# A change to a kernel

A Trainium2 kernel in raw Bass. Each change is traced through the code before it is run; then its result is given, and at the end why.

## The inputs

From the reference program:

~~~python
D_MODEL = 1024
BATCH = 1
SEQ = 512
DEPTH = 2
N_EVEN = (DEPTH + 1) // 2
N_ODD = DEPTH // 2
A_HEADS = 8
A_HEAD_DIM = 64
IDX_HEADS = 4
IDX_DIM = 64
TOPK_MAX = 256
Q_BLOCK = 128
B_HEADS = 4
B_DK = 64
B_DV = 128
GLA_RANK = 16
GLA_TAU = 16.0
GLA_CHUNK = 64
C_WIDTH = D_MODEL
CONV_WIDTH = 31
REL_BUCKETS = 32
REL_MAX_EXACT = 16
REL_MAX_DIST = 128
EPS = 1e-6
A_W = A_HEADS * A_HEAD_DIM
B_KW = B_HEADS * B_DK
B_VW = B_HEADS * B_DV
EVEN_SPLIT = [A_W, A_W, A_W, A_W,
              IDX_HEADS * IDX_DIM, IDX_DIM, IDX_HEADS,
              B_KW, B_KW, B_VW, B_VW, GLA_RANK]
EVEN_COLS = int(sum(EVEN_SPLIT))
ODD_SPLIT = [C_WIDTH, C_WIDTH, C_WIDTH]
ODD_COLS = int(sum(ODD_SPLIT))
MIX_W = A_W + B_VW
kernel_name = "hybrid_dsa_gla_conformer_block"
_drawn_inputs = setup_inputs
def setup_inputs(seed: int = 0) -> dict:
    key = jax.random.key(seed)
    ks = jax.random.split(key, 20)
    f32 = jnp.float32
    nrm = lambda k, shape, s: jax.random.normal(k, shape, f32) * s
    return {
        "x": nrm(ks[0], (BATCH, SEQ, D_MODEL), 1.0),
        "rel_bias": nrm(ks[1], (REL_BUCKETS, A_HEADS), 0.5),
        "norm_even": 1.0 + nrm(ks[2], (N_EVEN, D_MODEL), 0.02),
        "w_in_even": nrm(ks[3], (N_EVEN, D_MODEL, EVEN_COLS), D_MODEL ** -0.5),
        "w_gla_lr": nrm(ks[4], (N_EVEN, GLA_RANK, B_KW), GLA_RANK ** -0.5),
        "b_gla_lr": nrm(ks[5], (N_EVEN, B_KW), 0.1),
        "gla_norm": 1.0 + nrm(ks[6], (N_EVEN, B_DV), 0.02),
        "w_out_even": nrm(ks[7], (N_EVEN, MIX_W, D_MODEL), MIX_W ** -0.5),
        "norm_odd": 1.0 + nrm(ks[8], (N_ODD, D_MODEL), 0.02),
        "w_in_odd": nrm(ks[9], (N_ODD, D_MODEL, ODD_COLS), D_MODEL ** -0.5),
        "conv_w": nrm(ks[10], (N_ODD, CONV_WIDTH, C_WIDTH), CONV_WIDTH ** -0.5),
        "conv_b": nrm(ks[11], (N_ODD, C_WIDTH), 0.02),
        "conv_ln_g": 1.0 + nrm(ks[12], (N_ODD, C_WIDTH), 0.02),
        "conv_ln_b": nrm(ks[13], (N_ODD, C_WIDTH), 0.02),
        "w_out_odd": nrm(ks[14], (N_ODD, C_WIDTH, D_MODEL), C_WIDTH ** -0.5),
        "norm_f": 1.0 + nrm(ks[15], (D_MODEL,), 0.02),
    }
def setup_inputs(seed=0):
    import zlib
    import numpy as np
    out = dict(_drawn_inputs(seed))
    spreads = {}
    factors = {'norm_even': 2.949,
     'b_gla_lr': 2.97,
     'gla_norm': 6.568,
     'norm_odd': 6.336,
     'conv_b': 4.409,
     'conv_ln_g': 7.643,
     'conv_ln_b': 8.0,
     'norm_f': 2.864}
    for name, (base, spread) in spreads.items():
        noise = np.random.default_rng([zlib.crc32(name.encode()), seed]).standard_normal(out[name].shape)
        drawn = base * np.exp(spread * noise) if base else spread * noise
        out[name] = __import__('jax').numpy.asarray(drawn.astype(out[name].dtype))
    for name, factor in factors.items():
        out[name] = (out[name] * factor).astype(out[name].dtype)
    return out
~~~

## The kernel

This version passes the check below. Parts that the changes do not touch are left out, as marked.

~~~python
from contextlib import ExitStack
import concourse.bass as bass
from concourse import mybir
F32 = mybir.dt.float32
F32R = mybir.dt.float32r
BF16 = mybir.dt.bfloat16
I32 = mybir.dt.int32
U8 = mybir.dt.uint8
ALU = mybir.AluOpType
ACT = mybir.ActivationFunctionType
AX = mybir.AxisListType
P = 128
D = 1024
S = 512
KC = D // P
TB = S // P
EPS = 1e-6
AH, AD = 8, 64
IH, ID = 4, 64
BH, DK, DV = 4, 64, 128
RANK = 16
TAU = 16.0
TOPK = min(256, S // 4)
# ... lines 24 to 26 left out
NEG = -1.0e30
HIDDEN = -2.0e38
TAKEN = -3.0e38
C_QA, C_KA, C_VA, C_GA = 0, 512, 1024, 1536
C_QI = 2048
C_KI = C_QI + IH * ID
C_WI = C_KI + ID
C_QB = C_WI + IH
C_KB = C_QB + BH * DK
# ... lines 36 to 41 stand in the diff
    first = {}
    for d in range(S):
        if d < MAXEX:
            b = d
        else:
            b = min(NB - 1, MAXEX + int(math.log(d / MAXEX) / math.log(MAXD / MAXEX) * (NB - MAXEX) + 1e-6))
        first.setdefault(b, d)
    return [first[b] for b in range(NB)]
def plan_slots():
    a = lambda m, c: ("a", (0,), [(0, m, c, 256)])
# ... lines 52 to 58 stand in the diff
    s += b("e", C_VA, up) + b("e", C_GB, up) + b("e", C_GA, up)
    s += b("oe", 0, B_FIRST) + b("oe", 512, B_FIRST)
    vg = lambda c: ("a", (0,), [(0, "o", c * P, P), (P, "o", D + c * P, P)])
    gate = lambda n: a("o", 2 * D + n * 256)
# ... lines 63 to 65 left out
def hybrid_trunk(nc, x, rel_bias, norm_even, w_in_even, w_gla_lr, b_gla_lr, gla_norm, w_out_even,
# ... lines 67 to 69 left out
    WSRC = {"e": w_in_even[0], "oe": w_out_even[0], "o": w_in_odd[0], "oo": w_out_odd[0]}
    S_VB, S_QA, S_KA, S_VA, S_GB, S_GA, S_OE, S_ODD, S_OO = 4, 6, 8, 10, 12, 14, 16, 20, 32
    FIRST, evac_by = {}, []
    CHUNK, GATE = {}, {}
    for j, (kind, ks, pieces) in enumerate(SLOTS):
        if kind == "a":
            FIRST[j] = len(evac_by)
            if S_ODD <= j < S_OO:
                c0 = pieces[0][2]
                if c0 < D:
                    CHUNK[j] = c0 // P
                    evac_by += ["val", "act"]
                else:
# ... lines 83 to 89 stand in the diff
    def evacs_through(g, who):
        return sum(1 for e in evac_by[:g + 1] if e == who)
    raw_full, n_in = {}, [0, 0]
    for j, (_, ks, pieces) in enumerate(SLOTS):
# ... lines 94 to 96 left out
    with ctx:
        def sb(name, shape, dt=F32):
            return ctx.enter_context(nc.sbuf_tensor(name, shape, dt))
        def sem(name):
            return ctx.enter_context(nc.semaphore(name))
        w_raw = [sb(f"w_raw{i}", [P, 2048]) for i in range(2)]
        w_hi = [sb(f"w_hi{i}", [P, 2048], F32R) for i in range(3)]
        w_lo = [sb(f"w_lo{i}", [P, 2048], F32R) for i in range(3)]
        hT_hi = sb("hT_hi", [P, KC, S], F32R)
        hT_lo = sb("hT_lo", [P, KC, S], F32R)
        r_x = sb("r_x", [P, 4096])
        r_oa = sb("r_oa", [P, 2048])
        r_ob = sb("r_ob", [P, 2048])
        r_qa = sb("r_qa", [P, 2048])
        r_ka = sb("r_ka", [P, 2048])
        r_va = sb("r_va", [P, 2048])
        r_vb = sb("r_vb", [P, 2048])
        r_qkb = sb("r_qkb", [P, 2048])
        r_g = sb("r_g", [P, 4096])
        r_att = sb("r_att", [P, 2048])
        neg_mask = sb("neg_mask", [P, 1280], BF16)
        ident = sb("ident", [P, P])
        ident_bf = sb("ident_bf", [P, P], BF16)
        ones = sb("ones", [P, P])
        level_mask = sb("level_mask", [P, 6, P], U8)
        NROW = CW + 5
        pvec = sb("pvec", [P, KC, NROW])
# ... lines 124 to 131 stand in the diff
        ln_var = sb("ln_var", [P, TB])
        rstd = sb("rstd", [P, 16])
        minus_half = sb("minus_half", [P, 16])
        top8 = sb("top8", [P, 3, 8])
        row_max = sb("row_max", [P, TB * AH])
        neg_max = sb("neg_max", [P, TB * AH])
        row_sum = sb("row_sum", [P, TB * AH])
        row_inv = sb("row_inv", [P, TB * AH])
        chunk_decay = sb("chunk_decay", [P, 2, TB])
        state = sb("state", [P, TB, 2 * DV])
        x_t = r_x[:].rearrange("p (t d) -> p t d", t=TB)
        bias_tab = r_x[:].rearrange("p (h u) -> p h u", h=AH)
# ... lines 144 to 154 left out
        kiT = r_qa[:, 1024:1536]
        relu_b = [r_ka[:, 512 * i:512 * i + 512] for i in range(4)]
        score = {tb: r_va[:, o:o + P * (tb + 1)] for tb, o in ((1, 0), (2, 256), (3, 640))}
        MASK_AT = (0, 128, 384, 768)
# ... lines 159 to 170 left out
        bias_rev = r_vb[0:AH, 1024:1664]
# ... lines 172 to 192 left out
        bank = [ctx.enter_context(nc.psum_tensor(f"bank{i}", [P, 512], F32)) for i in range(8)]
        x_in = [sem(f"x_in{t}") for t in range(TB)]
        params_in = sem("params_in")
        rel_in = sem("rel_in")
        raw_in = [sem(f"raw_in{i}") for i in range(2)]
        table_in = sem("table_in")
# ... lines 199 to 203 left out
        hi_ready = sem("hi_ready")
        lo_ready = sem("lo_ready")
# ... lines 206 to 209 left out
        normed = sem("normed")
        params_T = sem("params_T")
        pvec_ready = sem("pvec_ready")
        rev_ready = sem("rev_ready")
        xor_ready = sem("xor_ready")
        hT_in_bank = sem("hT_in_bank")
        hT_hi_ready = sem("hT_hi_ready")
        hT_ready = sem("hT_ready")
        half_used = sem("half_used")
# ... lines 219 to 224 stand in the diff
        z_added = sem("z_added")
        softplus = sem("softplus")
        bsum_ready = sem("bsum_ready")
# ... lines 228 to 232 left out
        mask_ready = sem("mask_ready")
# ... lines 234 to 265 left out
        topk_step = sem("topk_step")
# ... lines 267 to 281 left out
        ITEM_NO = {it: n for n, it in enumerate(ITEMS)}
        FILLS = ["k0", "k1"] + [(lv, h) for lv in LEVELS for h in range(BH)] + [(0, h) for h in range(BH)]
        OB_FILLS = [f"ob{t}{par}" for t in range(TB) for par in range(2)]
        FILLS += ["kv0", "kv1", "kv2"] + OB_FILLS
        FILL_NO = {f: n for n, f in enumerate(FILLS)}
        FILL_AT = {}
        for s_, its in ITEM_STEP.items():
            for half, it in enumerate(its):
                FILL_AT[(s_, half if len(its) == 2 else 1)] = ["k0", "k1"] if it == "k" else [(it, h) for h in range(BH)]
        FILL_AT[(11, 0)] = [(0, h) for h in range(BH)] + ["kv0", "kv1", "kv2"]
        FILL_AT[(11, 1)] = OB_FILLS
        LAST_FILL = {"k": FILL_NO["k1"], **{lv: FILL_NO[(lv, BH - 1)] for lv in LEVELS}}
        NSTEP = TB * AH
# ... lines 295 to 305 stand in the diff
            x_rows = x[0].rearrange("(t p) d -> t p d", p=P)
            sp.dma_start(x_t[:, 0, :], x_rows[0]).then_inc(x_in[0], 16)
            sp.dma_start(param_rows[0:CW, :], conv_w[0]).then_inc(params_in, 16)
            for r, v in ((ROW_NE, norm_even), (ROW_NO, norm_odd), (ROW_CB, conv_b), (ROW_LG, conv_ln_g),
                         (ROW_LB, conv_ln_b)):
# ... lines 311 to 317 stand in the diff
                kind, ks, pieces = SLOTS[j]
                if j >= 2:
                    sp.wait_ge(lo_ready, j - 1)
                for at, m, c0, n in pieces:
                    if kind == "a":
                        dst = w_raw[j % 2][:].rearrange("p (k n) -> p k n", k=KC)[:, :, at:at + n]
                        src = WSRC[m].rearrange("(k p) n -> p k n", p=P)[:, :, c0:c0 + n]
                    else:
                        dst = w_raw[j % 2][:].rearrange("p (k n) -> p k n", k=4)
                        src = WSRC[m].rearrange("(k p) n -> p k n", p=P)[:, ks[0]:ks[0] + 4, c0:c0 + n]
                    sp.dma_start(dst, src).then_inc(raw_in[j % 2], 16)
            load(0)
# ... lines 330 to 342 stand in the diff
                if j == S_ODD + 4:
                    sp.wait_ge(group_done, FIRST[S_ODD])
                    sp.dma_start(nf_row, norm_f.rearrange("(a n) -> a n", a=1).to_broadcast([P, D])).then_inc(nf_in, 16)
                load(j)
            out_rows = out[0].rearrange("(t p) d -> t p d", p=P)
            for t in range(TB):
                for half in range(2):
                    cols = slice(512 * half, 512 * half + 512)
                    sp.wait_ge(y_ready, 2 * t + half + 1)
                    sp.dma_start(out_rows[t][:, cols], x_t[:, t, cols]).then_inc(out_done, 16)
            sp.wait_ge(out_done, 16 * 2 * TB)
        @block.gpsimd
        def _(pool):
# ... lines 356 to 360 left out
            def affine(dst, src, op, fill, step, mult):
                return nc.gpsimd.affine_select(out=dst, in_=src, compare_op=op, fill=fill, base=0,
                                               pattern=[[step, P]], channel_multiplier=mult)
            link(nc.gpsimd.memset(ident[:], 0.0))
            link(affine(ident[:], ident[:], ALU.not_equal, 1.0, -1, 1))
# ... lines 366 to 370 left out
            link(nc.gpsimd.memset(neg_mask[:, 0:P], 0.0))
            affine(neg_mask[:, 0:P], neg_mask[:, 0:P], ALU.is_ge, NEG, -1, 1).then_inc(pool_const, 1)
# ... lines 373 to 377 left out
                                        ALU.pow).then_inc(done, 1)
            def split_lo(j):
                pool.wait_ge(hi_ready, j + 1)
# ... lines 381 to 396 stand in the diff
            nc.gpsimd.memset(r_att[:], 0.0).then_inc(att_zero, 1)
            def diff(it):
                n = ITEM_NO[it]
# ... lines 400 to 426 left out
            for s_ in range(NS):
                if s_ + 2 < NS:
                    split_lo(s_ + 2)
                if s_ == 2:
                    for n, tb in enumerate((1, 2, 3)):
                        pool.wait_ge(score_step, IH * (n + 1))
                        diag = score[tb][:, P * tb:P * tb + P]
                        affine(diag, diag, ALU.is_ge, HIDDEN, -1, 1).then_inc(causal_ready, 1)
# ... lines 435 to 446 left out
                if s_ == S_OO - 1:
# ... lines 448 to 452 left out
                    for c in range(KC):
                        pool.wait_ge(hT_hi_ready, 3 * KC + c + 1)
                        nc.gpsimd.tensor_tensor(hT_lo[:, c, :], m_f32[c % 4], hT_hi[:, c, :].bitcast(F32),
# ... lines 456 to 459 left out
        def _(act):
# ... lines 461 to 464 left out
                act.wait_ge(act_chain, chain[0])
            def split_hi(j):
                act.wait_ge(raw_in[j % 2], raw_full[j])
# ... lines 468 to 474 stand in the diff
            def hT_high(rnd, order, bank_of, scale):
                for n, c in enumerate(order):
                    act.wait_ge(hT_in_bank, KC * rnd + n + 1)
                    nc.scalar.activation(hT_hi[:, c, :], bank[bank_of(n)][:], ACT.Copy,
                                         scale=scale(c)).then_inc(hT_hi_ready, 1)
            def empty(g, dst, rows=P, scale=1.0, func=ACT.Copy):
                act.wait_ge(group_done, g + 1)
                nc.scalar.activation(dst, bank[g % 4][0:rows, :], func, scale=scale).then_inc(act_emptied, 1)
# ... lines 483 to 489 left out
            hT_high(0, range(KC), lambda n: n, lambda c: pvec[:, c, ROW_NE:ROW_NE + 1])
# ... lines 491 to 495 left out
            def soft(n):
# ... lines 497 to 499 left out
                w = P * (n // AH + 1)
                nc.scalar.activation(prob[n % 2][:, 0:w], logit[n % 2][:, 0:w], ACT.Exp, bias=neg_max[:, n:n + 1],
                                     accum_out=row_sum[:, n:n + 1]).then_inc(prob_ready, 1)
            for s_ in range(S_OE):
                if s_ + 2 < NS:
                    split_hi(s_ + 2)
                g = FIRST[s_]
                if s_ == 0:
# ... lines 508 to 515 stand in the diff
                    nc.scalar.activation(wi[:], bank[6][:, 0:TB * (RANK + IH)].rearrange(
                        "p (t c) -> p t c", t=TB)[:, :, RANK:], ACT.Copy,
                        scale=ID ** -0.5 * IH ** -0.5).then_inc(wi_ready, 1)
                    n = 0
                    for tb in (1, 2, 3):
                        for h in range(IH):
# ... lines 522 to 525 left out
                            nc.scalar.activation(relu_b[n % 4][:, 0:w], bank[4 + n % 2][:, 0:w],
                                                 ACT.Relu).then_inc(relu_ready, 1)
                            n += 1
                    empty(g + 1, qbT[:, S:], scale=DK ** -0.5)
# ... lines 530 to 533 left out
                elif s_ == 3:
                    empty(g, kbT[:, 0:S])
                    empty(g + 1, kbT[:, S:])
                    act.wait_ge(bsum_ready, 1)
                    nc.scalar.activation(q_dec, bsum, ACT.Exp, scale=1.0 / TAU).then_inc(exp_ready, 1)
                elif s_ == S_VB + 1:
                    act.wait_ge(table_in, 16 * AH)
# ... lines 541 to 544 left out
                elif S_QA <= s_ < S_VA:
                    its = ITEM_STEP.get(s_ + 1, [])
                    c = 2 * (s_ - S_QA) if s_ < S_KA else 2 * (s_ - S_KA)
                    if s_ == S_KA:
                        act.wait_ge(score_step, 3 * IH)
# ... lines 550 to 557 left out
                elif s_ == S_VA + 1:
                    act.wait_ge(mask_ready, 3)
                    for t in range(TB):
                        empty(g + t, va[:, t, :])
# ... lines 562 to 567 left out
                elif s_ >= ATT_S0:
                    for u in range(TB):
                        n0 = AH * (s_ - ATT_S0) + 2 * u
# ... lines 571 to 574 left out
                        if s_ == S_GB + 1:
                            if u == 0:
                                act.wait_ge(fill_done, len(FILLS))
                            empty(g + u, gate_b[:, u, :])
                        if s_ == S_GA + 1 and u < TB - 1:
                            empty(g + u, gate_a[:, u, :])
                    if s_ == S_GB + 1:
                        act.wait_ge(act_emptied, evacs_through(FIRST[S_GB] + 3, "act"))
                        nc.scalar.activation(r_vb[:], r_vb[:], ACT.Silu).then_inc(gates_silu, 1)
            act.wait_ge(act_emptied, evacs_through(FIRST[S_GA] + 2, "act"))
# ... lines 585 to 591 stand in the diff
                        act.wait_ge(dve_emptied, base + TB * half + t + 1)
                        n = TB * half + t
                        if n0 + n:
                            act.wait_ge(half_squares, n0 + n)
                        nc.scalar.activation(sq_junk[:, 0:512], x_t[:, t, 512 * half:512 * half + 512], ACT.Square,
                                             accum_out=half_sq[:, n:n + 1]).then_inc(half_squares, 1)
            for s_ in range(S_OE, S_ODD):
# ... lines 599 to 601 left out
            hT_high(2, range(KC), lambda n: 4 + n % 4, lambda c: pvec[:, c, ROW_NO:ROW_NO + 1])
            def products(c):
                act.wait_ge(u_ready, c + 1)
                for k in range(POOL_TAPS):
                    tap = PE_TAPS + k
                    src = upad[c % 3][:, tap:tap + S]
                    if k == 0:
                        if c >= 3:
                            act.wait_ge(conv_done, c - 2)
                        nc.scalar.activation(pool_acc[c % 3], src, ACT.Identity, scale=pvec[:, c, tap:tap + 1],
# ... lines 612 to 624 left out
            for s_ in range(S_ODD, S_OO):
                split_hi(s_ + 2)
                g = FIRST[s_]
                if s_ in CHUNK:
# ... lines 629 to 636 left out
                    act.wait_ge(group_done, g + 2)
                    nc.scalar.activation(sgl[c % 2], bank[(g + 1) % 4][:], ACT.Sigmoid).then_inc(act_emptied, 1)
# ... lines 639 to 647 left out
            act.wait_ge(act_emptied, evacs_through(FIRST[S_OO] - 1, "act"))
            nc.scalar.activation(r_qa[:], r_qa[:], ACT.Silu).then_inc(gates_silu, 1)
            nc.scalar.activation(r_ka[:], r_ka[:], ACT.Silu).then_inc(gates_silu, 1)
            for c in range(KC):
# ... lines 652 to 654 left out
                if c >= 1:
                    act.wait_ge(m_ready, c)
                    nc.scalar.activation(hT_hi[:, c - 1, :], m_f32[(c - 1) % 4], ACT.Copy).then_inc(hT_hi_ready, 1)
            act.wait_ge(m_ready, KC)
            nc.scalar.activation(hT_hi[:, KC - 1, :], m_f32[(KC - 1) % 4], ACT.Copy).then_inc(hT_hi_ready, 1)
# ... lines 660 to 663 left out
        def _(dve):
# ... lines 665 to 669 left out
            def scale_rows(t, count):
                dve.wait_ge(rstd_ready, count)
                nc.vector.tensor_scalar(oa[:, t, :], x_t[:, t, 0:512], rstd[:, t:t + 1], None, ALU.mult)
                nc.vector.tensor_scalar(ob[:, t, :], x_t[:, t, 512:], rstd[:, t:t + 1], None,
                                        ALU.mult).then_inc(normed, 1)
            def row_variance(t, n0):
# ... lines 676 to 678 left out
                nc.vector.scalar_tensor_tensor(out=stat[:, t:t + 1], in0=half_sq[:, TB + t:TB + t + 1], scalar=1.0 / D,
                                               in1=stat[:, t:t + 1], op0=ALU.mult, op1=ALU.add).then_inc(var_ready, 1)
            def hT_low(rnd, order, bank_of, scale):
                for n, c in enumerate(order):
                    dve.wait_ge(hT_hi_ready, KC * rnd + n + 1)
                    nc.vector.scalar_tensor_tensor(
                        out=hT_lo[:, c, :], in0=bank[bank_of(n)][:], scalar=scale(c),
                        in1=hT_hi[:, c, :].bitcast(F32), op0=ALU.mult, op1=ALU.subtract).then_inc(hT_ready, 1)
# ... lines 687 to 689 left out
            nc.vector.tensor_copy(pb3[:, 0:3], bank[1][:, 0:3]).then_inc(pvec_ready, 1)
# ... lines 691 to 706 left out
            nc.vector.memset(bias_rev[:, S:S + P], 0.0).then_inc(rev_ready, 1)
# ... lines 708 to 713 left out
            nc.vector.tensor_copy(level_mask[:, 5, :], ident[:]).then_inc(masks_ready, 1)
            for i in range(2):
                dve.wait_ge(z_done, i + 1)
                nc.vector.tensor_scalar(lin[0][:, S * i:S * i + S], bank[7][:], pb3[:, i:i + 1], None,
# ... lines 718 to 720 left out
            for tb in (1, 2, 3):
                w = P * (tb + 1)
                for h in range(IH):
                    dve.wait_ge(relu_ready, n + 1)
                    if h == 0:
                        ins = nc.vector.tensor_scalar(score[tb], relu_b[n % 4][:, 0:w], wi[:, tb, 0:1], None, ALU.mult)
                    else:
                        dve.wait_ge(score_step, n)
                        ins = nc.vector.scalar_tensor_tensor(out=score[tb], in0=relu_b[n % 4][:, 0:w],
                                                             scalar=wi[:, tb, h:h + 1], in1=score[tb],
                                                             op0=ALU.mult, op1=ALU.add)
# ... lines 732 to 735 left out
                                                op1=ALU.subtract))
            for b in range(8):
                ins = nc.vector.tensor_tensor_scan(bsum[:, P * b:P * b + P], ones[:], lin[2][:, P * b:P * b + P],
# ... lines 739 to 746 stand in the diff
                            dve.wait_ge(topk_step, n - 2)
                        if step == 0:
                            ins = nc.vector.max(top8[:, tb - 1, :], score[tb])
                        else:
# ... lines 751 to 761 stand in the diff
            def operand(it):
                n = ITEM_NO[it]
                dve.wait_ge(exp_ready, n + 2)
                v = lin[n % 4]
                if it == "k":
                    nc.vector.tensor_tensor(v, v, kbT, ALU.mult).then_inc(operand_ready, 1)
                    return
                vv, kv, qv = (a.rearrange("p (b c) -> p b c", c=2 * it) for a in (v, kbT, qbT))
                nc.vector.tensor_tensor(vv[:, :, 0:it], vv[:, :, 0:it], kv[:, :, 0:it], ALU.mult)
                nc.vector.tensor_tensor(vv[:, :, it:], vv[:, :, it:], qv[:, :, it:],
                                        ALU.mult).then_inc(operand_ready, 1)
            def empty_fill(f):
                n = FILL_NO[f]
                b = bank[4 + n % 4]
# ... lines 776 to 798 left out
                if f[:2] == "kv":
# ... lines 800 to 803 left out
                    for i in range(2):
                        ins = nc.vector.scalar_tensor_tensor(
                            out=state[:, t + 1, DV * i:DV * i + DV], in0=state[:, t, DV * i:DV * i + DV],
                            scalar=chunk_decay[:, i, t:t + 1], in1=b[:, DV * i:DV * i + DV], op0=ALU.mult, op1=ALU.add)
# ... lines 808 to 810 left out
                nc.vector.tensor_copy(ob[:, t, :].rearrange("p (i r e) -> p i r e", i=2, r=2)[:, :, par, :],
                                      b[:, 0:2 * DV].rearrange("p (i e) -> p i e", i=2)).then_inc(fill_emptied, 1)
            operand("k")
# ... lines 814 to 825 stand in the diff
                dve.wait_ge(ob_squared, t + 1)
                nc.vector.tensor_reduce(stat[:, 4 * t:4 * t + 4], sq_b[t % 2].rearrange("p (h e) -> p h e", h=BH),
                                        AX.X, ALU.add).then_inc(ob_summed, 1)
            def logits(n):
                tb, h = divmod(n, AH)
# ... lines 831 to 834 left out
                nc.vector.tensor_tensor_reduce(out=logit[n % 2][:, 0:w], in0=bank[4 + n % 2][:, 0:w],
                                               in1=bias_tab[:, h, S - w:S], scale=1.0, scalar=-3.0e38, op0=ALU.add,
                                               op1=ALU.max, accum_out=row_max[:, n:n + 1]).then_inc(logit_ready, 1)
                dve.wait_ge(logit_ready, n + 1)
                nc.vector.tensor_scalar(neg_max[:, n:n + 1], row_max[:, n:n + 1], -1.0, None,
                                        ALU.mult).then_inc(max_ready, 1)
            def empty_oa(tb):
                dve.wait_ge(pv_done, AH * (tb + 1))
                link(nc.vector.reciprocal(row_inv[:, AH * tb:AH * tb + AH], row_sum[:, AH * tb:AH * tb + AH]))
                inv = row_inv[:, AH * tb:AH * tb + AH].unsqueeze(2).to_broadcast([P, AH, AD])
                nc.vector.tensor_tensor(oa[:, tb, :].rearrange("p (h d) -> p h d", h=AH),
                                        bank[7][:].rearrange("p (h d) -> p h d", h=AH), inv,
                                        ALU.mult).then_inc(oa_emptied, 1)
            dve.wait_ge(table_in, 16 * AH)
            logits(0)
            for n in range(NSTEP):
                if n + 1 < NSTEP:
                    logits(n + 1)
                w = P * (n // AH + 1)
# ... lines 854 to 856 left out
                nc.vector.tensor_copy(probT[n % 2][:, 0:w], bank[6][:, 0:w]).then_inc(probT_ready, 1)
                if n % AH == 0 and n:
                    empty_oa(n // AH - 1)
                if n == 2:
                    dve.wait_ge(ob_summed, TB)
                    nc.vector.tensor_scalar(stat[:], stat[:], 1.0 / DV, EPS, ALU.mult, ALU.add).then_inc(ob_var, 1)
                if n == 20:
                    dve.wait_ge(gates_silu, 1)
                    nc.vector.tensor_tensor(r_ob[:], r_ob[:], r_vb[:], ALU.mult).then_inc(mixed_b, 1)
                if n == 6:
                    dve.wait_ge(ob_rstd, 1)
                    g16 = r_ob[:].rearrange("p (g e) -> p g e", e=DV)
                    link(nc.vector.tensor_tensor(g16, g16, rstd[:].unsqueeze(2).to_broadcast([P, 16, DV]), ALU.mult))
            dve.wait_ge(gates_silu, 2)
            dve.wait_ge(oa_emptied, TB - 1)
            nc.vector.tensor_tensor(oa[:, 0:TB - 1, :], oa[:, 0:TB - 1, :], gate_a[:, 0:TB - 1, :],
                                    ALU.mult).then_inc(mixed_a, 1)
            empty_oa(TB - 1)
            dve.wait_ge(oa_emptied, TB)
# ... lines 876 to 882 stand in the diff
                        g = FIRST[s0 + 2 * half] + t
# ... lines 884 to 894 stand in the diff
            for i in range(3):
                ins = nc.vector.memset(upad[i][:, 0:CW - 1], 0.0)
            link(ins)
            chunk_slots = sorted(CHUNK, key=lambda j: CHUNK[j])
            def glu(c):
                g = FIRST[chunk_slots[c]]
                dve.wait_ge(act_emptied, evacs_through(g + 1, "act"))
                nc.vector.tensor_tensor(upad[c % 3][:, CW - 1:PADW], bank[g % 4][:], sgl[c % 2],
                                        ALU.mult).then_inc(u_ready, 1)
            FIRST_TAP = PE_TAPS + POOL_TAPS
            taps = list(range(FIRST_TAP, CW))
# ... lines 906 to 908 left out
            def tap(c, i):
                acc = bank[4 + c % 3][:]
# ... lines 911 to 915 left out
                nc.vector.scalar_tensor_tensor(
                    out=acc if i < len(taps) - 1 else conv_y(c), in0=upad[c % 3][:, k:k + S],
                    scalar=pvec[:, c, k:k + 1], in1=acc, op0=ALU.mult,
# ... lines 919 to 932 left out
            for c in range(KC):
                nc.vector.scalar_tensor_tensor(out=conv_y(c), in0=bank[7][:], scalar=-1.0 / D, in1=conv_y(c),
                                               op0=ALU.mult, op1=ALU.add).then_inc(centred, 1)
            dve.wait_ge(lnvar_done, 1)
            nc.vector.tensor_scalar(ln_var[:], bank[4][:, 0:TB], 1.0 / D, EPS, ALU.mult, ALU.add).then_inc(lnvar_ready, 1)
# ... lines 938 to 944 left out
            for c in range(KC + 1):
                if c < KC:
                    nc.vector.tensor_tensor(conv_y(c), conv_y(c), bank[5][:], ALU.mult).then_inc(scaled, 1)
                if c >= 1:
# ... lines 949 to 951 left out
                    nc.vector.tensor_tensor(m_f32[(c - 1) % 4], conv_y(c - 1), gate_s(c - 1), ALU.mult).then_inc(m_ready, 1)
            dve.wait_ge(nf_in, 16)
            def final_rows(t):
                dve.wait_ge(rstd_ready, 2 * TB + t + 1)
                for half in range(2):
                    cols = slice(512 * half, 512 * half + 512)
                    nc.vector.scalar_tensor_tensor(out=x_t[:, t, cols], in0=x_t[:, t, cols], scalar=rstd[:, t:t + 1],
                                                   in1=nf_row[:, cols], op0=ALU.mult, op1=ALU.mult).then_inc(y_ready, 1)
            residual(S_OO, lambda t: row_variance(t, 2 * TB), final_rows)
        @block.tensor
        def _(pe):
            pe.wait_ge(pool_chain, 2)
            pe.wait_ge(params_in, 16 * 9)
# ... lines 965 to 968 left out
            nc.tensor.transpose(bank[1][:, 0:3], small_rows[:], ident[0:3, 0:3]).then_inc(params_T, 1)
            def transpose_rows(rnd, order, ready, bank_of, reuse):
                for first in (0, 4):
                    for t in range(TB):
                        for n in range(first, first + 4):
                            ready(n, t)
                            if t == 0 and n >= 4 and reuse:
                                pe.wait_ge(hT_ready, KC * rnd + n - 3)
                            ins = nc.tensor.transpose(bank[bank_of(n)][:, P * t:P * t + P], hx(t, order[n]), ident[:])
                            if t == TB - 1:
                                ins.then_inc(hT_in_bank, 1)
            pe.wait_ge(pvec_ready, 2)
            transpose_rows(0, range(KC), lambda n, t: pe.wait_ge(normed, t + 1), lambda n: n, False)
            def bank_free(g):
# ... lines 983 to 985 left out
                if evac_by[g - 4] == "act":
                    pe.wait_ge(act_emptied, evacs_through(g - 4, "act"))
                elif evac_by[g - 4] == "val":
                    pe.wait_ge(u_ready, evacs_through(g - 4, "val"))
                else:
# ... lines 991 to 1008 stand in the diff
                ks = SLOTS[j][1]
                first, final = j % 2 == 0, j % 2 == 1
                if first and part[0] == 0:
                    bank_free(g)
                wh = w_hi[j % 3][:].rearrange("p (k n) -> p k n", k=4)
                wl = w_lo[j % 3][:].rearrange("p (k n) -> p k n", k=4)
                for i in range(*part):
                    k = ks[i]
                    if hT_round is not None:
                        pe.wait_ge(hT_ready, KC * hT_round + (i if first else 4 + i) + 1)
                    for q, (h, w) in enumerate(((hT_hi, wh), (hT_hi, wl), (hT_lo, wh))):
                        ins = nc.tensor.matmul(bank[g % 4][:], h[:, k, P * t:P * t + P], w[:, i, :],
                                               start=(first and i == 0 and q == 0), stop=(final and i == 3 and q == 2))
                if part[1] == 4:
                    if final:
# ... lines 1024 to 1044 stand in the diff
                    if n >= 2:
                        pe.wait_ge(relu_ready, n - 1)
                    p0 = 64 * (h % 2)
                    nc.tensor.matmul(bank[4 + n % 2][:, 0:P * (tb + 1)], qiT[p0:p0 + 64, h // 2, P * tb:P * tb + P],
                                     kiT[p0:p0 + 64, 0:P * (tb + 1)], start=True, stop=True).then_inc(idx_done, 1)
# ... lines 1050 to 1056 stand in the diff
                n = FILL_NO[f]
                b = bank[4 + n % 4]
                if n >= 4:
                    pe.wait_ge(fill_emptied, n - 3)
                if f in ("k0", "k1"):
# ... lines 1062 to 1066 left out
                    for a, t in enumerate((0, 1) if f == "k0" else (2,)):
                        for i in range(2):
                            ins = nc.tensor.transpose(b[:, 256 * a + P * i:256 * a + P * i + P],
                                                      lin[0][:, S * i + P * t:S * i + P * t + P], ident[:])
                    ins.then_inc(fill_done, 1)
                    return
                if isinstance(f, tuple):
# ... lines 1074 to 1076 left out
                    p0, at = 64 * (h % 2), S * (h // 2)
# ... lines 1078 to 1095 left out
                pe.wait_ge(fill_emptied, FILL_NO[(0, BH - 1)] + 1)
# ... lines 1097 to 1109 left out
            def qk(n):
                tb, h = divmod(n, AH)
                w, p0 = P * (tb + 1), 64 * (h % 2)
                if n == 0:
                    pe.wait_ge(fill_emptied, len(FILLS))
                    pe.wait_ge(act_emptied, evacs_through(FIRST[S_VA] - 1, "act"))
# ... lines 1116 to 1120 left out
                if tb and h == 0:
                    pe.wait_ge(mask_ready, tb)
# ... lines 1123 to 1132 left out
            def pv(n):
                tb, h = divmod(n, AH)
                pe.wait_ge(probT_ready, n + 1)
                if n == 0:
                    pe.wait_ge(act_emptied, evacs_through(FIRST[S_VA] + 3, "act"))
# ... lines 1138 to 1143 left out
            for s_ in range(3, S_OE):
                slot_ready(s_)
                if SLOTS[s_][0] == "a":
                    for half in range(2):
                        group_a(s_, half)
                        fills(s_, half)
                elif s_ < ATT_S0:
                    for half in range(2):
                        unit_b(s_, 2 * half)
                        unit_b(s_, 2 * half + 1)
                        fills(s_, half)
                    if s_ == ATT_S0 - 1:
                        qk(0)
                else:
                    for t in range(TB):
                        for half in range(2):
                            n = AH * (s_ - ATT_S0) + 2 * t + half
                            if n + 1 < NSTEP:
                                qk(n + 1)
                            unit_b(s_, t, part=(2 * half, 2 * half + 2))
# ... lines 1164 to 1167 left out
            pe.wait_ge(act_emptied, evacs_through(FIRST[S_OE] - 1, "act"))
            pe.wait_ge(mixed_b, 1)
            def rows_mixed(n, t):
                if n >= 4:
# ... lines 1172 to 1178 stand in the diff
                    unit_b(s_, t, hT_round=1 if s_ < S_OE + 2 and t == 0 else None)
            transpose_rows(2, range(KC), lambda n, t: pe.wait_ge(normed, TB + t + 1), lambda n: 4 + n % 4, True)
            def pe_taps(c):
# ... lines 1182 to 1185 left out
                for k in range(PE_TAPS):
                    ins = nc.tensor.matmul(bank[4 + c % 3][:], tap_diag[c % 2][k], upad[c % 3][:, k:k + S],
                                           start=(k == 0), stop=(k == PE_TAPS - 1))
                ins.then_inc(taps_done, 1)
            def ln_sum(c):
                pe.wait_ge(conv_done, c + 1)
                ins = nc.tensor.matmul(bank[7][:], ones[:], conv_y(c), start=(c == 0), stop=(c == KC - 1))
                if c == KC - 1:
                    ins.then_inc(mean_done, 1)
            for s_ in range(S_ODD, S_OO):
                slot_ready(s_)
                group_a(s_, 0, hT_round=2 if s_ == S_ODD else None)
# ... lines 1198 to 1239 left out
~~~

## The check

Each version is built for the chip and then run in the instruction-level simulator with its race detector on. The run must end, and the outputs must be finite and agree with the reference within bounds. A version can fail by a data race, a semaphore race, a deadlock, NaN or inf, wrong values, a read of memory that it has not written, or a refusal by the build. The simulator fills memory that was never written with NaN and refuses most reads of bytes that still belong to an earlier tile. The race detector takes semaphore waits and drains, with what follows from them, as order. Queue order serves between TensorE's matmuls and transposes, except in the row-tile case below; on another engine it does not order a compute instruction's write after an earlier compute instruction's read, whatever the distance. It also counts as data races, when nothing orders them, two engines on one PSUM bank and 32-partition quadrant, reads included; two matmuls from different row tiles of one tiling mode into one bank and quadrant; and two Pool instructions in which different Q7 cores both read or both write the same 16 partitions, the cores being counted from each operand's start partition. A wait on an engine's compute instruction covers its earlier compute instructions. Most reads of SBUF or PSUM bytes last written under another tensor's name are refused, padding included.

## Change 1, to the kernel above

~~~diff
--- before.py
+++ after.py
@@ -36,6 +36,7 @@
 C_VB = C_KB + BH * DK
 C_GB = C_VB + BH * DV
 C_LR = C_GB + BH * DV
+M_KI = ID + RANK + IH
 B_FIRST = (4, 5, 6, 7, 0, 1, 2, 3)
 def bucket_starts():
     import math
@@ -52,7 +53,7 @@
     b = lambda m, c, ks: [("b", ks[0:4], [(0, m, c, 512)]), ("b", ks[4:8], [(0, m, c, 512)])]
     up = tuple(range(KC))
     s = [a("e", C_QI),
-         ("a", (0,), [(0, "e", C_KI, ID), (ID, "e", C_KI, ID), (128, "e", C_LR, RANK), (144, "e", C_WI, IH)]),
+         ("a", (0,), [(0, "e", C_KI, ID), (ID, "e", C_LR, RANK), (ID + RANK, "e", C_WI, IH)]),
          a("e", C_QB), a("e", C_KB)]
     s += b("e", C_VB, up)
     s += [a("e", C_QA), a("e", C_QA + 256), a("e", C_KA), a("e", C_KA + 256)]
@@ -83,7 +84,7 @@
                     GATE[j] = (c0 - 2 * D) // P
                     evac_by += ["act", "act"]
             else:
-                evac_by += ["act", "act"]
+                evac_by += ["act"] if j == 1 else ["act", "act"]
         elif j % 2 == 0:
             FIRST[j] = FIRST[j + 1] = len(evac_by)
             evac_by += ["residual" if j >= S_OE else "act"] * TB
@@ -124,8 +125,8 @@
         pb3 = sb("pb3", [P, 4])
         small_rows = sb("small_rows", [3, P])
         rel_rows = sb("rel_rows", [AH, NB])
-        w_lr = sb("w_lr", [RANK, BH * DK])
-        lwT = sb("lwT", [RANK + IH, S])
+        w_lr = sb("w_lr", [ID + RANK, BH * DK])
+        lwT = sb("lwT", [M_KI, S])
         wi = sb("wi", [P, TB, IH])
         stat = sb("stat", [P, 16])
         half_sq = sb("half_sq", [P, 2 * TB])
@@ -219,6 +220,8 @@
         group_done = sem("group_done")
         act_emptied = sem("act_emptied")
         dve_emptied = sem("dve_emptied")
+        ki_ready = sem("ki_ready")
+        ki_twice = sem("ki_twice")
         wi_T = sem("wi_T")
         wi_ready = sem("wi_ready")
         z_done = sem("z_done")
@@ -295,11 +298,13 @@
         ATT_S0 = S_GB
         def wait_slot_used(eng, j):
             if SLOTS[j][0] == "a":
-                eng.wait_ge(group_done, FIRST[j] + 2)
+                eng.wait_ge(group_done, FIRST[j] + (1 if j == 1 else 2))
             elif j % 2:
                 eng.wait_ge(group_done, FIRST[j] + TB)
             else:
                 eng.wait_ge(half_used, sum(1 for i in range(0, j + 1, 2) if SLOTS[i][0] == "b"))
+        def mixed_bank(n):
+            return (FIRST[S_OE] + n) % 4 if n < 4 else n
         block = ctx.enter_context(nc.Block())
         @block.sync
         def _(sp):
@@ -311,7 +316,7 @@
                 sp.dma_start(param_rows[r:r + 1, :], v).then_inc(params_in, 16)
             sp.dma_start(small_rows[0:2, :], b_gla_lr[0].rearrange("(a n) -> a n", a=2)).then_inc(params_in, 16)
             sp.dma_start(small_rows[2:3, :], gla_norm).then_inc(params_in, 16)
-            sp.dma_start(w_lr[:], w_gla_lr[0]).then_inc(params_in, 16)
+            sp.dma_start(w_lr[ID:ID + RANK, :], w_gla_lr[0]).then_inc(params_in, 16)
             for t in range(1, TB):
                 sp.dma_start(x_t[:, t, :], x_rows[t]).then_inc(x_in[t], 16)
             def load(j):
@@ -330,13 +335,17 @@
             sp.dma_start(rel_rows[:], rel_bias.rearrange("b h -> h b"),
                          allow_slow_non_contiguous=True).then_inc(rel_in, 16)
             load(1)
-            sp.wait_ge(rev_ready, 1)
-            sp.wait_ge(normed, TB)
-            for h in range(AH):
-                row = bias_rev[h:h + 1, 127:127 + S]
-                src = bass.AP(row.tensor, row.offset, [list(row.ap[0]), [-1, P], [1, S]])
-                sp.dma_start(bias_tab[:, h, :], src).then_inc(table_in, 16)
             for j in range(2, NS):
+                if j == 3:
+                    sp.wait_ge(rev_ready, 1)
+                    sp.wait_ge(normed, TB)
+                    for h in range(AH):
+                        row = bias_rev[h:h + 1, 127:127 + S]
+                        src = bass.AP(row.tensor, row.offset, [list(row.ap[0]), [-1, P], [1, S]])
+                        sp.dma_start(bias_tab[:, h, :], src).then_inc(table_in, 16)
+                if j == 4:
+                    sp.wait_ge(ki_ready, 1)
+                    sp.dma_start(kiT[ID:2 * ID, :], kiT[0:ID, :]).then_inc(ki_twice, 16)
                 if j == S_OE + 2:
                     sp.wait_ge(logit_ready, NSTEP)
                     sp.dma_start(x_t, x[0].rearrange("(t p) d -> p t d", p=P)).then_inc(x_again, 16)
@@ -381,16 +390,16 @@
                 if j >= 3:
                     wait_slot_used(pool, j - 3)
                 if j == 1:
-                    v = lambda t: t[:].rearrange("p (k n) -> p k n", k=KC)[:, :, 0:148]
+                    v = lambda t: t[:].rearrange("p (k n) -> p k n", k=KC)[:, :, 0:M_KI]
                 else:
                     v = lambda t: t[:]
                 nc.gpsimd.tensor_tensor(v(w_lo[j % 3]), v(w_raw[j % 2]), v(w_hi[j % 3]).bitcast(F32),
                                         ALU.subtract).then_inc(lo_ready, 1)
             for t in range(TB):
                 rsqrt(t, t + 1, var_ready, t + 1, rstd_ready)
+            split_lo(0)
             pool.wait_ge(xor_ready, 1)
             affine(ixor_up, ixor, ALU.is_gt, 0.0, 1, -1).then_inc(pool_const, 1)
-            split_lo(0)
             split_lo(1)
             pool.wait_ge(params_T, 2)
             pool.wait_ge(squares, TB)
@@ -468,7 +477,7 @@
                 if j >= 3:
                     wait_slot_used(act, j - 3)
                 if j == 1:
-                    v = lambda t: t[:].rearrange("p (k n) -> p k n", k=KC)[:, :, 0:148]
+                    v = lambda t: t[:].rearrange("p (k n) -> p k n", k=KC)[:, :, 0:M_KI]
                 else:
                     v = lambda t: t[:]
                 nc.scalar.activation(v(w_hi[j % 3]), v(w_raw[j % 2]), ACT.Copy).then_inc(hi_ready, 1)
@@ -508,8 +517,9 @@
                     empty(g, qiT[:, 0, :])
                     empty(g + 1, qiT[:, 1, :])
                 elif s_ == 1:
-                    empty(g, kiT)
-                    empty(g + 1, lwT[:], rows=RANK + IH)
+                    act.wait_ge(group_done, g + 1)
+                    nc.scalar.activation(kiT[0:ID, :], bank[g % 4][0:ID, :], ACT.Copy).then_inc(ki_ready, 1)
+                    nc.scalar.activation(lwT[ID:M_KI, :], bank[g % 4][ID:M_KI, :], ACT.Copy).then_inc(act_emptied, 1)
                 elif s_ == 2:
                     empty(g, qbT[:, 0:S], scale=DK ** -0.5)
                     act.wait_ge(wi_T, 1)
@@ -585,7 +595,7 @@
             nc.scalar.activation(gate_a[:, 0:TB - 1, :], gate_a[:, 0:TB - 1, :], ACT.Silu).then_inc(gates_silu, 1)
             empty(FIRST[S_GA] + TB - 1, gate_a[:, TB - 1, :], func=ACT.Silu)
             wait_slot_used(act, S_OE - 1)
-            hT_high(1, B_FIRST, lambda n: n, lambda c: 1.0 if c < 4 else pb3[:, 2:3])
+            hT_high(1, B_FIRST, mixed_bank, lambda c: 1.0 if c < 4 else pb3[:, 2:3])
             def row_squares(base, n0):
                 for half in range(2):
                     for t in range(TB):
@@ -739,8 +749,8 @@
                                                    0.0, ALU.mult, ALU.add)
             ins.then_inc(bsum_ready, 1)
             dve.wait_ge(causal_ready, 3)
-            n = 0
-            for r in range(TOPK // 8):
+            def topk_round(r):
+                n = 6 * r
                 for step in range(2):
                     for tb in (1, 2, 3):
                         if n >= 3:
@@ -751,11 +761,16 @@
                             ins = nc.vector.match_replace(score[tb], top8[:, tb - 1, :], score[tb], TAKEN)
                         ins.then_inc(topk_step, 1)
                         n += 1
-            dve.wait_ge(topk_step, n)
-            for tb in (1, 2, 3):
-                w = P * (tb + 1)
-                nc.vector.tensor_scalar(neg_mask[:, MASK_AT[tb]:MASK_AT[tb] + w], score[tb],
-                                        0.5 * (HIDDEN + TAKEN), NEG, ALU.is_gt, ALU.mult).then_inc(mask_ready, 1)
+            def topk_masks():
+                dve.wait_ge(topk_step, 6 * ROUNDS)
+                for tb in (1, 2, 3):
+                    w = P * (tb + 1)
+                    nc.vector.tensor_scalar(neg_mask[:, MASK_AT[tb]:MASK_AT[tb] + w], score[tb],
+                                            0.5 * (HIDDEN + TAKEN), NEG, ALU.is_gt, ALU.mult).then_inc(mask_ready, 1)
+            ROUNDS = TOPK // 8
+            EARLY_ROUNDS = ROUNDS - 8
+            for r in range(EARLY_ROUNDS):
+                topk_round(r)
             dve.wait_ge(exp_ready, 1)
             link(nc.vector.tensor_copy(chunk_decay[:], q_dec.rearrange("p (i t c) -> p i t c", i=2, c=P)[:, :, :, P - 1]))
             nc.vector.tensor_tensor(q_dec, q_dec, qbT, ALU.mult).then_inc(operand_ready, 1)
@@ -814,12 +829,19 @@
             operand(64)
             for f in ("k0", "k1"):
                 empty_fill(f)
+            late = EARLY_ROUNDS
             for s_ in range(7, 11):
                 for it in ITEM_STEP[s_]:
                     for h in range(BH):
                         empty_fill((it, h))
+                    if late < ROUNDS:
+                        topk_round(late)
+                        late += 1
                 for it in ITEM_STEP.get(s_ + 1, []):
                     operand(it)
+            for r in range(late, ROUNDS):
+                topk_round(r)
+            topk_masks()
             for f in FILLS[FILL_NO[(0, 0)]:]:
                 empty_fill(f)
             for t in range(TB):
@@ -876,7 +898,7 @@
             dve.wait_ge(act_emptied, evacs_through(FIRST[S_GA] + TB - 1, "act"))
             nc.vector.tensor_tensor(oa[:, TB - 1, :], oa[:, TB - 1, :], gate_a[:, TB - 1, :],
                                     ALU.mult).then_inc(mixed_a, 1)
-            hT_low(1, B_FIRST, lambda n: n, lambda c: 1.0 if c < 4 else pb3[:, 2:3])
+            hT_low(1, B_FIRST, mixed_bank, lambda c: 1.0 if c < 4 else pb3[:, 2:3])
             def residual(s0, variance, scaled_rows):
                 for half in range(2):
                     for t in range(TB):
@@ -884,11 +906,9 @@
                         dve.wait_ge(group_done, g + 1)
                         xs = x_t[:, t, 512 * half:512 * half + 512]
                         nc.vector.tensor_tensor(xs, bank[g % 4][:], xs, ALU.add).then_inc(dve_emptied, 1)
-                        if half and t:
-                            variance(t - 1)
-                            scaled_rows(t - 1)
-                variance(TB - 1)
-                scaled_rows(TB - 1)
+                        if half:
+                            variance(t)
+                            scaled_rows(t)
             dve.wait_ge(x_again, 16)
             residual(S_OE, lambda t: row_variance(t, 0), lambda t: scale_rows(t, TB + t + 1))
             hT_low(2, range(KC), lambda n: 4 + n % 4, lambda c: pvec[:, c, ROW_NO:ROW_NO + 1])
@@ -991,18 +1011,27 @@
                     pe.wait_ge(dve_emptied, evacs_through(g - 4, "residual"))
             def slot_ready(j):
                 pe.wait_ge(lo_ready, j + 1)
-            def group_a(j, i, hT_round=None):
+            def group_a(j, i, hT_round=None, between=None):
                 g = FIRST[j] + i
                 bank_free(g)
-                m = 128 if j != 1 or i == 0 else RANK + IH
+                m = M_KI if j == 1 else P
                 wh = w_hi[j % 3][:].rearrange("p (k n) -> p k n", k=KC)
                 wl = w_lo[j % 3][:].rearrange("p (k n) -> p k n", k=KC)
-                for k in range(KC):
-                    if hT_round is not None:
+                passes = ((wh, hT_hi), (wh, hT_lo), (wl, hT_hi))
+                if j == 0 and i == 0:
+                    order = [(k, q) for k in range(KC) for q in (0, 1)] + [(k, 2) for k in range(KC)]
+                else:
+                    order = [(k, q) for k in range(KC) for q in range(3)]
+                for n, (k, q) in enumerate(order):
+                    if hT_round is not None and q == 0:
                         pe.wait_ge(hT_ready, KC * hT_round + k + 1)
-                    for q, (w, h) in enumerate(((wh, hT_hi), (wh, hT_lo), (wl, hT_hi))):
-                        ins = nc.tensor.matmul(bank[g % 4][0:m, :], w[:, k, P * i:P * i + m], h[:, k, :],
-                                               start=(k == 0 and q == 0), stop=(k == KC - 1 and q == 2))
+                    if j == 0 and i == 0 and (k, q) == (0, 2):
+                        pe.wait_ge(lo_ready, 1)
+                    if between is not None and n == 3 * KC // 2:
+                        between()
+                    w, h = passes[q]
+                    ins = nc.tensor.matmul(bank[g % 4][0:m, :], w[:, k, P * i:P * i + m], h[:, k, :],
+                                           start=(n == 0), stop=(n == 3 * KC - 1))
                 ins.then_inc(group_done, 1)
             def unit_b(j, t, part=(0, 4), hT_round=None):
                 g = FIRST[j] + t
@@ -1024,21 +1053,22 @@
                         ins.then_inc(group_done, 1)
                     elif t == TB - 1:
                         ins.then_inc(half_used, 1)
-            slot_ready(0)
+            pe.wait_ge(hi_ready, 1)
             group_a(0, 0, hT_round=0)
             group_a(0, 1)
             slot_ready(1)
             group_a(1, 0)
-            group_a(1, 1)
             slot_ready(2)
             group_a(2, 0)
-            pe.wait_ge(act_emptied, 4)
+            pe.wait_ge(act_emptied, 3)
             pe.wait_ge(hT_ready, KC)
             for t in range(TB):
-                ins = nc.tensor.transpose(bank[6][:, (RANK + IH) * t:(RANK + IH) * (t + 1)], lwT[:, P * t:P * t + P],
-                                          ident[0:RANK + IH, 0:RANK + IH])
+                ins = nc.tensor.transpose(bank[6][:, (RANK + IH) * t:(RANK + IH) * (t + 1)],
+                                          lwT[ID:M_KI, P * t:P * t + P], ident[ID:M_KI, ID:M_KI])
             ins.then_inc(wi_T, 1)
-            nc.tensor.matmul(bank[7][:], w_lr[:, 0:P], lwT[0:RANK, :], start=True, stop=True).then_inc(z_done, 1)
+            nc.tensor.matmul(bank[7][:], w_lr[ID:ID + RANK, 0:P], lwT[ID:ID + RANK, :], start=True,
+                             stop=True).then_inc(z_done, 1)
+            pe.wait_ge(ki_twice, 16)
             n = 0
             for tb in (1, 2, 3):
                 for h in range(IH):
@@ -1050,7 +1080,7 @@
                     n += 1
                 if tb == 1:
                     pe.wait_ge(z_added, 1)
-                    nc.tensor.matmul(bank[7][:], w_lr[:, P:2 * P], lwT[0:RANK, :], start=True,
+                    nc.tensor.matmul(bank[7][:], w_lr[ID:ID + RANK, P:2 * P], lwT[ID:ID + RANK, :], start=True,
                                      stop=True).then_inc(z_done, 1)
             group_a(2, 1)
             def fill(f):
@@ -1172,7 +1202,7 @@
                     pe.wait_ge(mixed_a, 1 if t < TB - 1 else 2)
                 if n == 7:
                     pe.wait_ge(oa_emptied, TB)
-            transpose_rows(1, B_FIRST, rows_mixed, lambda n: n, False)
+            transpose_rows(1, B_FIRST, rows_mixed, mixed_bank, False)
             for s_ in range(S_OE, S_ODD):
                 slot_ready(s_)
                 for t in range(TB):
~~~

### Trace

1. Hunks in order.
- `M_KI = 84`; slot 1 pieces become ki 0:64, lr 64:80, wi 80:84; `evac_by` gets one entry for slot 1.
- `w_lr` has 80 rows and `lwT` 84; semaphores `ki_ready`, `ki_twice` are new.
- `wait_slot_used` uses +1 for slot 1; `mixed_bank` is new.
- SP: `w_lr` DMA goes to rows 64:80; table DMAs move to j == 3; a kiT copy is added at j == 4.
- Pool: `split_lo(0)` moves ahead of the `xor_ready` wait; both splits of slot 1 are 84 wide.
- ACT: slot 1 evacuation is split in two; round 1 hT uses `mixed_bank`.
- DVE: top-k is cut into rounds, half of them moved among the fills; `residual` loses its one-row lag.
- PE: `group_a` has a new order for slot 0; the lr/wi operands sit at partition 64.

2. Group numbering. Slot 0 owns groups 0,1; slot 1 group 2; slot 2 groups 3,4; slot 3 groups 5,6; VB 7..10; slots 6 to 9 groups 11..18; VA 19..22; GB 23..26; GA 27..30; OE 31..38; ODD 39..62; OO from 63. PE issues one `group_a(1, 0)`, so `group_done` keeps pace: slot 1 is used at 3 = FIRST+1.

3. Does `act_emptied` still match? ACT raises it for groups 0 and 1, then once on the `lwT` write: 3. PE has `pe.wait_ge(act_emptied, 3)`. The kiT read of bank 2 raises only `ki_ready`, but it precedes the `lwT` instruction on ACT, and a wait on a compute instruction covers its engine's earlier compute instructions. Group 6, next in bank 2, has `evacs_through(2, "act")` = 3, covering both reads.

4. Operands at partition 64. `w_lr[64:80]` comes from its DMA; the wait of 16 * 9 still counts nine DMAs (conv_w, five rows, two small, w_lr). `lwT[64:84]` is written by ACT from bank 2 rows 64:84, which the 84-column matmul filled. The z matmul reads both operands at 64, K=16. The transpose takes `ident[64:84, 64:84]`, a true identity block, K=20. The Trainium skill's TensorE page lets a row tile start at 0/32/64/96 and matches it to the operands' start. Columns 16:20 of each transposed block are wi, as `[:, :, RANK:]` expects. All these row tiles are at 64, so within bank 6 or bank 7 no second row tile of their mode appears here.

5. Slot 1 columns. The DMA fills 0:84 of each k block of `w_raw[1]`, both splits touch 0:84, and the matmul reads `w[:, k, 0:84]`. Nothing unwritten is read. The `raw_full` formula is left out; it loops over `pieces`.

6. kiT's upper half. ACT writes rows 0:64, then SP waits `ki_ready` 1 and copies to rows 64:128. Odd heads read at p0 = 64. PE has `pe.wait_ge(ki_twice, 16)`, the full count, before the first index matmul. Even heads are ordered by the same chain.

7. Can SP block itself? j=2: load(2) needs `lo_ready` 1. j=3: tables need `rev_ready` and `normed` 4; load(3) needs `lo_ready` 2. j=4: `ki_ready` needs ACT at s_=1, which first runs split_hi(3), needing load(3), already issued, and `group_done` 2. Group 2 needs slots 0 and 1 only. Load(4), wanted by ACT at s_=2, follows. No circle.

8. Pool's moved split. `split_lo(0)` now holds back the `pool_const` raised on `ixor_up`. It needs `hi_ready` 1, thus ACT's split_hi(0), whose position is left out. The printed work ahead of `hT_high(0, ...)` leans on `normed`, and Pool's four rsqrt calls stand before the split. No printed line closes a cycle. Operands start at partition 0 on both neighbours, so the Q7 core split is the same.

9. Slot 0's order. PE waits `hi_ready` 1, then runs (0,0),(0,1),(1,0)...(7,1), then (0,2)..(7,2). Each (k,0) waits `hT_ready` k+1; (0,2) waits `lo_ready` 1. Bank 0's first write follows `hT_ready` 1, that is DVE's last read of bank 0. All 24 products occur once; start is n == 0, stop n == 23. Other slots keep the k-major order, and the q == 0 wait covers q 1 and 2. `between` stays None in the printed calls.

10. Is `mixed_bank` right? FIRST[S_OE] % 4 = 3, so transposes n=0..3 land in banks 3,0,1,2, and 4..7 in themselves. hT_high, hT_low and transpose_rows all take it. Group 31 writes bank 3; its i=0 matmul waits `hT_ready` 8+1, freeing transpose 0. Unit t=1 writes bank 0 after `hT_ready` 12. With the old identity map, group 31 would have hit the bank of transpose 3. It closes.

11. Top-k. TOPK = 128, ROUNDS 16, EARLY 8. Round 0 has n 0..5; round 8 starts at n=48, waiting `topk_step` 46; the last n is 95. `topk_masks` waits 96 = 16*6. The n-2 wait covers instruction n-3, the one for the same tb. A late shortfall is made up by `range(late, ROUNDS)`.

12. Does anything overwrite `score` during the longer life? It lies in r_va 0:1152. ACT writes `va` only after `act.wait_ge(mask_ready, 3)`. Other aliases of r_va are left out. For a cycle: masks come before DVE's (0,0) fills; ACT at s_=11 waits for masks; the DVE rounds need nothing from ACT beyond exps at s_ up to 9. PE's mask waits begin at tb 1. No cycle appears.

13. `residual` without lag. After add(1,t), DVE waits for ACT's square of that tile, itself waiting on the `dve_emptied` just raised, then Pool's rstd. PE's half 1 banks (groups 35..38) were freed by half 0 adds, so PE and split_lo(21) proceed without DVE. The wait inside `row_variance` is left out. `final_rows` overwrites x_t after the rstd chain, which follows the square's read.

14. Weighing. No counter, bank or operand breaks in the printed lines. The riskiest new access is PE's read of `kiT[64:128]`, closed by `pe.wait_ge(ki_twice, 16)`; the renumbered banks are closed by `mixed_bank`. The remaining doubt is in the unseen aliases of r_va and hidden waits. The forecast is a pass.

Verdict before the run: it passes the check (chance of passing: 83 in 100).

### Result

The version passed the check.

## Why change 1 passed

A near version failed with a data race:

~~~text
PsumBankConflict: PSUM bank conflict (core 0): PE WRITE(bank3) and the earlier Activation READ(bank3) both use PSUM bank 3, partitions 0-31, and nothing orders them: the earlier instruction is Activation instruction #129 and engine PE is only synchronized with Activation instructions through #126.
Prior Instruction I-854 : ACT Activation wait:S[hT_in_bank]>=12 out=[dt.float32r@hT_hi_set+3584:[[4096, 128], [1, 512]]] in=[dt.float32@bank3_set:[[512, 128], [1, 512]], 0, dt.float32@pb3_set+2:[[4, 128], [1, 1]], 0] func=ActivationFunctionType.Copy  update:S[hT_hi_ready]++1
[cut]
~~~

From that version to this one:

~~~diff
--- before.py
+++ after.py
@@ -304,4 +304,6 @@
             else:
                 eng.wait_ge(half_used, sum(1 for i in range(0, j + 1, 2) if SLOTS[i][0] == "b"))
+        def mixed_bank(n):
+            return (FIRST[S_OE] + n) % 4 if n < 4 else n
         block = ctx.enter_context(nc.Block())
         @block.sync
@@ -594,5 +596,5 @@
             empty(FIRST[S_GA] + TB - 1, gate_a[:, TB - 1, :], func=ACT.Silu)
             wait_slot_used(act, S_OE - 1)
-            hT_high(1, B_FIRST, lambda n: n, lambda c: 1.0 if c < 4 else pb3[:, 2:3])
+            hT_high(1, B_FIRST, mixed_bank, lambda c: 1.0 if c < 4 else pb3[:, 2:3])
             def row_squares(base, n0):
                 for half in range(2):
@@ -897,5 +899,5 @@
             nc.vector.tensor_tensor(oa[:, TB - 1, :], oa[:, TB - 1, :], gate_a[:, TB - 1, :],
                                     ALU.mult).then_inc(mixed_a, 1)
-            hT_low(1, B_FIRST, lambda n: n, lambda c: 1.0 if c < 4 else pb3[:, 2:3])
+            hT_low(1, B_FIRST, mixed_bank, lambda c: 1.0 if c < 4 else pb3[:, 2:3])
             def residual(s0, variance, scaled_rows):
                 for half in range(2):
@@ -1201,5 +1203,5 @@
                 if n == 7:
                     pe.wait_ge(oa_emptied, TB)
-            transpose_rows(1, B_FIRST, rows_mixed, lambda n: n, False)
+            transpose_rows(1, B_FIRST, rows_mixed, mixed_bank, False)
             for s_ in range(S_OE, S_ODD):
                 slot_ready(s_)
~~~

The weakest place is the bank renumbering. `evac_by += ["act"] if j == 1 else ["act", "act"]` removes one group, so `FIRST[S_OE]` falls from 32 to 31 and the first output group moves from bank 0 to bank 3.

Of round 1, its first matmul waits only for `hT_ready` 8+1, the first chunk transposed. With `lambda n: n`, transpose 0 lies in bank 0 and bank 3 holds transpose 3, which is chunk `B_FIRST[3]` = 7. In the near version's message the ACT read waits `hT_in_bank` 12 = 8+3+1, so it is that transpose's read, and its output offset 3584 = 7 * 512 is chunk 7. PE is known to be synchronized only through Activation #126. If #126 to #129 are four consecutive chunk reads, #126 reads transpose 0, which fits the wait for 9. The PE write is likely group 31's first matmul; the printed part of the message does not name it.

`return (FIRST[S_OE] + n) % 4 if n < 4 else n` gives banks 3, 0, 1, 2. Now `hT_ready` 9 covers the reads of bank 3 by both ACT and DVE. The first unit reaches `hT_ready` 12 before the next one writes bank 0. Transposes, `hT_high` and `hT_low` share the map. The kernel before the change was protected because 32 % 4 is 0.

The rule, two engines on one PSUM bank and quadrant unordered, comes from the check and the message; the Trainium skill's PSUM page agrees.

The trace in hindsight. Step 10 decided it: group 31 in bank 3, the wait of 8+1, and the identity map hitting transpose 3. The near version's run agrees with that counterfactual on bank and chunk. Step 2's numbering, 31 for the first output group, recounts correctly.

Steps 5, 8, 12 and 13 rest partly on left-out lines: the `raw_full` formula, where ACT does its first splits, the aliases of `r_va`, and the order of Pool's later work beside the row variance. The pass settles those doubts for the simulator: no race, deadlock or foreign read was reported there. Behaviour on the chip is not run.

To carry over. When a change adds or removes a group in a sequence whose bank is its number modulo 4, recompute every fixed bank map that later groups reuse, and check that the first wait before each reuse covers that bank's own last readers.
